# A change to a kernel

A Trainium2 kernel in Tile. Each change is traced through the code before it is run; then its result is given, and at the end why.

## The inputs

From the reference program:

~~~python
D_MODEL = 1024
BATCH = 1
SEQ = 2048
DEPTH = 1
D_INNER = D_MODEL
M_WIDTH = D_INNER // 2
M_HEADS = 4
M_HEAD_DIM = M_WIDTH // M_HEADS
H_WIDTH = D_INNER - M_WIDTH
H_GROUPS = 8
HYENA_ORDER = 2
N_DIR = 2
CHUNK = 128
FILTER_EMB = 33
FILTER_HIDDEN = 64
N_SIN = 3
DECAY_TARGET = 1e-2
FAST_DECAY_PCT = 0.3
SLOW_DECAY_PCT = 1.5
D_FF = 4 * D_MODEL
N_GATE = 2 * N_DIR * M_HEADS
EPS = 1e-6
OFF_MQ = 0
OFF_MK = OFF_MQ + M_WIDTH
OFF_HV = OFF_MK + M_WIDTH
OFF_HX1 = OFF_HV + H_WIDTH
OFF_HX2 = OFF_HX1 + H_WIDTH
N_CONV = OFF_HX2 + H_WIDTH
OFF_MV = N_CONV
OFF_MO = OFF_MV + M_WIDTH
OFF_GATE = OFF_MO + M_WIDTH
N_IN = OFF_GATE + N_GATE
kernel_name = "hybrid_mlstm_hyena_sandwich_block"
_drawn_inputs = setup_inputs
def setup_inputs(seed: int = 0) -> dict:
    key = jax.random.key(seed)
    ks = jax.random.split(key, 32)
    f32 = jnp.float32
    nrm = lambda k, shape, scale: jax.random.normal(k, shape, f32) * scale
    gain = lambda k, n: 1.0 + 0.05 * jax.random.normal(k, (n,), f32)
    i_bias = nrm(ks[6], (M_HEADS,), 0.1)
    f_bias = jnp.linspace(3.0, 6.0, M_HEADS, dtype=f32) + nrm(ks[7], (M_HEADS,), 0.1)
    i_bias_b = nrm(ks[8], (M_HEADS,), 0.1)
    f_bias_b = jnp.linspace(3.0, 6.0, M_HEADS, dtype=f32) + nrm(ks[9], (M_HEADS,), 0.1)
    return {
        "x": jax.random.normal(ks[0], (BATCH, SEQ, D_MODEL), f32),
        "norm_mix_pre": gain(ks[1], D_MODEL),
        "norm_mix_post": gain(ks[2], D_MODEL),
        "norm_mlp_pre": gain(ks[3], D_MODEL),
        "norm_mlp_post": gain(ks[4], D_MODEL),
        "w_in": nrm(ks[5], (D_MODEL, N_IN), D_MODEL ** -0.5),
        "b_gates": jnp.concatenate([i_bias, f_bias, i_bias_b, f_bias_b]),
        "conv_w": nrm(ks[10], (3, N_CONV), 3 ** -0.5),
        "conv_b": nrm(ks[11], (N_CONV,), 0.02),
        "mlstm_norm_w": gain(ks[12], M_WIDTH),
        "hyena_norm_w": gain(ks[13], H_WIDTH),
        "filt_w1": nrm(ks[14], (FILTER_EMB, FILTER_HIDDEN), FILTER_EMB ** -0.5),
        "filt_b1": nrm(ks[15], (FILTER_HIDDEN,), 0.02),
        "filt_w2": nrm(ks[16], (FILTER_HIDDEN, FILTER_HIDDEN), FILTER_HIDDEN ** -0.5),
        "filt_b2": nrm(ks[17], (FILTER_HIDDEN,), 0.02),
        "filt_w3": nrm(ks[18], (FILTER_HIDDEN, FILTER_HIDDEN), FILTER_HIDDEN ** -0.5),
        "filt_b3": nrm(ks[19], (FILTER_HIDDEN,), 0.02),
        "filt_w4": nrm(ks[20], (FILTER_HIDDEN, N_DIR * HYENA_ORDER * H_WIDTH), FILTER_HIDDEN ** -0.5),
        "filt_freq": 1.0 + 0.05 * jax.random.normal(ks[21], (N_SIN, FILTER_HIDDEN), f32),
        "filt_bias": nrm(ks[22], (HYENA_ORDER, H_WIDTH), 0.1),
        "w_out": nrm(ks[23], (D_INNER, D_MODEL), D_INNER ** -0.5),
        "w_mlp_in": nrm(ks[24], (D_MODEL, D_FF), D_MODEL ** -0.5),
        "w_mlp_out": nrm(ks[25], (D_FF, D_MODEL), D_FF ** -0.5),
    }
def setup_inputs(seed=0):
    import zlib
    import numpy as np
    out = dict(_drawn_inputs(seed))
    spreads = {}
    factors = {'filt_bias': 3.608}
    for name, (base, spread) in spreads.items():
        noise = np.random.default_rng([zlib.crc32(name.encode()), seed]).standard_normal(out[name].shape)
        drawn = base * np.exp(spread * noise) if base else spread * noise
        out[name] = __import__('jax').numpy.asarray(drawn.astype(out[name].dtype))
    for name, factor in factors.items():
        out[name] = (out[name] * factor).astype(out[name].dtype)
    return out
~~~

## The kernel

This version passes the check below. Parts that the changes do not touch are left out, as marked.

~~~python
import math
from contextlib import ExitStack
import numpy as np
import concourse.bass as bass
from concourse import mybir
F32 = mybir.dt.float32
F32R = mybir.dt.float32r
AF = mybir.ActivationFunctionType
ALU = mybir.AluOpType
AX = mybir.AxisListType
PSUM = bass.MemoryType.PSUM
DRAM = bass.MemoryType.DRAM
# ... lines 13 to 31 left out
def host_constants():
# ... lines 33 to 43 left out
    s1 = np.zeros((128, 2, 128))
# ... lines 45 to 49 left out
    for b in range(4):
        q, r = slice(b, 128, 4), slice(b * 32, b * 32 + 32)
        s1[q, 0, q] = re
        s1[q, 1, q] = im
# ... lines 54 to 92 left out
    out["c_s1"] = pack(s1, "s1")
# ... lines 94 to 120 left out
class Builder:
# ... lines 122 to 124 left out
    def mm3(self, ps, w, x, first, last):
        pe = self.pe
        if not isinstance(x, tuple):
            pe.matmul(ps, w, x, start=first, stop=last)
            return
        pe.matmul(ps, w[1], x[0], start=first, stop=False)
        pe.matmul(ps, w[0], x[1], start=False, stop=False)
        pe.matmul(ps, w[0], x[0], start=False, stop=last)
# ... lines 133 to 139 left out
    def operand(self, wk, src, name, bufs, eng_lo=None, eng_hi=None, tags=None):
        if name not in SPLIT:
            return src
        tags = tags or ("hi" + name, "lo" + name)
        hi, lo = (wk.tile(list(src.shape), F32R, tag=t, name=t, bufs=n) for t, n in zip(tags, bufs))
        self.split(hi, lo, src, eng_lo, eng_hi)
        return hi, lo
# ... lines 147 to 158 left out
    def parts(self, wk, src, tag, bufs, eng_hi=None, eng_lo=None):
        hi, lo = (wk.tile(list(src.shape), F32R, tag=tag, name=tag, bufs=bufs) for _ in range(2))
# ... lines 161 to 166 left out
    def skew(n, lag, early, late, cost=1.0):
        held = {}
        for i in range(n + lag):
            if i < n:
                held[i] = early(i)
            if i >= lag:
                late(i - lag, held.pop(i - lag))
            yield cost
    @staticmethod
    def drive(work, *leads):
        need = done = 0.0
        for lead in leads:
            for n in lead:
                need += n
                while done < need:
                    n = next(work, None)
# ... lines 183 to 196 left out
    def build(self):
        tc, nc = self.tc, self.nc
        with ExitStack() as c:
# ... lines 200 to 206 left out
            self.small = [cp.tile(shape, F32, name=name) for name, shape in (
                ("st", [128, 2]), ("ms", [128, 2]), ("sr", [8, 16, 2]), ("mr", [8, 17]), ("gm", [128, 1]), ("dc", [128, 1]))]
# ... lines 209 to 225 left out
            with ExitStack() as c2:
# ... lines 227 to 229 left out
                with ExitStack() as c3:
                    for i, _ in enumerate(self.normalise(c3, work)):
# ... lines 232 to 241 left out
            hy, early, late, ms = (c.enter_context(ExitStack()) for _ in range(4))
# ... lines 243 to 247 left out
            with tc.manual_schedule():
                self.drive(work, self.long_conv(hyp, hy, early))
                for _ in work:
# ... lines 251 to 266 left out
            for _ in range(6):
                next(out)
# ... lines 269 to 274 left out
            for _ in out:
# ... lines 276 to 282 left out
    def long_conv(self, pools, hy, early):
# ... lines 284 to 288 left out
        self.mh = [{} for _ in range(4)]
# ... lines 290 to 299 left out
        wk = c.enter_context(tc.tile_pool(name="kwk", bufs=2, side="right"))
        ps = c.enter_context(tc.tile_pool(name="kps", bufs=2, space=PSUM, side="right"))
        yield from self.filter_net(kp, wk, ps, consts)
        yield from self.filter_spectra(kp, wk, ps, c.enter_context(tc.tile_pool(name="kmps", bufs=1, space=PSUM, side="right")))
# ... lines 304 to 343 left out
    def filter_spectra(self, kp, wk, ps, ps2):
# ... lines 345 to 349 left out
        w4 = self.operand(kp, w4f, "w4", (1, 1))
# ... lines 351 to 363 left out
        def filt(i):
# ... lines 365 to 390 left out
            return self.operand(wk, kt, "s1k", (2, 2))
        def spread(i, x):
# ... lines 393 to 395 left out
            if o == 0:
                ew["st"] = wk.tile([128, 2, 512], F32, tag="kst", name="kst", bufs=2)
            st = ew["st"]
            act.copy(st[:, o], p2)
            if o == 1:
                self.load(self.dk.rearrange("j (b h q) o c -> b h j q o c", b=4, h=8)[g % 4][g // 4], st)
        ew = {}
        yield from self.skew(64, 2, filt, spread, 1.4)
    def norm_tile(self, wk, xt, wb, tag, bufs=2):
# ... lines 405 to 419 left out
    def normalise(self, c, conv):
        tc, io = self.tc, self.io
        act, dve = self.act, self.dve
        wk = c.enter_context(tc.tile_pool(name="nwk", bufs=2))
# ... lines 424 to 431 left out
        for p in range(9):
# ... lines 433 to 448 left out
            if p > 0:
                for i in range(2):
                    t = 2 * p - 2 + i
                    self.transpose_split(ps, xs.pop(t), *self.hn[t // 4], 128 * (t % 4), "tp", 3)
                if p % 2 == 0:
                    for _ in range(3):
                        next(conv)
# ... lines 456 to 469 left out
            return w
        return fetch, chunk, 8 // nk
    @staticmethod
    def row_block(chunks, k):
        nk = 8 // len(chunks)
        return tuple(e[:, k % nk, :] for e in chunks[k // nk])
    def hn_tile(self, t, k):
        return tuple(e[:, k, 128 * (t % 4):128 * (t % 4) + 128] for e in self.hn[t // 4])
    def convolved(self, cts, then):
        wk, hn, cw = self.pw, self.hn, self.cw
        pe, dve, act, pool = self.pe, self.dve, self.act, self.pool
        n = 4 * len(cts)
        fetched, weights, pts, ys, sts = {}, {}, {}, {}, {}
        def ahead(c, step):
            if c >= len(cts):
                next(then)
                return
            fetch, chunk, m = self.in_weights(128 * cts[c], 128)
            if step == 0:
                fetched[c] = [fetch(q) for q in range(m)]
            else:
                weights.setdefault(c, []).append(chunk(fetched[c][step - 1]))
        def of(i):
            return cts[i // 4], i % 4
        def block(i, ks):
            ct, b = of(i)
            if ks[0] == 0:
                pts[i] = self.pp.tile([128, 512], F32, tag="pp", name="pt")
            for k in ks:
                self.mm3(pts[i], self.row_block(weights[i // 4], k), (hn[b][0][:, k, :], hn[b][1][:, k, :]), k == 0, k == 7)
        def centre(i):
            ct, b = of(i)
            yc = ys[i] = wk.tile([128, 512], F32, tag="yc", name="yc", bufs=4)
            act.activation(yc, pts[i], AF.Identity, scale=cw[:, ct, 1:2], bias=cw[:, ct, 3:4])
        def sides(i):
            (ct, b), pt, yc = of(i), pts[i], ys[i]
            def add(y, at, p, src, w):
                dve.scalar_tensor_tensor(y[:, at], p[:, src], cw[:, ct, w:w + 1], y[:, at], ALU.mult, ALU.add)
            if b > 0:
                add(ys[i - 1], slice(511, 512), pt, slice(0, 1), 2)
                add(yc, slice(0, 1), pts.pop(i - 1), slice(511, 512), 0)
            add(yc, slice(1, 512), pt, slice(0, 511), 0)
            add(yc, slice(0, 511), pt, slice(1, 512), 2)
            if b == 3:
                pts.pop(i)
        def gated(i):
            if of(i)[0] < 8:
                act.activation(ys[i], ys[i], AF.Silu)
        def turn(i):
            ct, b = of(i)
            if ct < 8:
                return
            pt = sts[i] = self.pp.tile([128, 4, 128], F32, tag="ptt", name="ptt", bufs=1)
            for q in range(4):
                pe.transpose(pt[:, q, :], ys[i][:, 128 * q:128 * q + 128], self.eye)
        def stored(i):
            (ct, b), yc = of(i), ys.pop(i)
            if ct < 8:
                self.load(self.qk[ct // 4][ct % 4][:, 512 * b:512 * b + 512], yc)
                return
            which, cc = (ct - 8) // 4, 128 * (ct % 4)
            st = wk.tile([128, 520], F32, tag="vst", name="vst")[:, 0:512].rearrange("p (q c) -> p q c", q=4)
            act.copy(st, sts.pop(i))
            dst = self.vp[which].rearrange("h (b a) c -> (h b) a c", a=32)
            for e in range(2):
                pool.dma_start(dst[:, 8 * b + e:8 * b + 8:2, cc:cc + 128], st[64 * e:64 * e + 64])
        for step in range(3):
            ahead(0, step)
        for i in range(n + 3):
            live, b = i < n, i % 4
            if live:
                block(i, range(0, 3))
            if 1 <= i <= n:
                centre(i - 1)
            if i >= 3:
                turn(i - 3)
            if live and b == 1:
                ahead(i // 4 + 1, 0)
            yield 2.04 if live else next(then)
            if live:
# ... lines 550 to 562 stand in the diff
    def values_project(self):
        wk, act, dve, N = self.pw, self.act, self.dve, 260
        raws, chunks, pts, sts = {}, {}, {}, {}
        def fetch(g, q):
            raws[g, q] = self.in_weights(2560 + N * g, N)[0](q)
        def chunk(g, q):
            chunks[g, q] = self.in_weights(2560 + N * g, N)[1](raws.pop((g, q)))
        bg = self.cp_bg
        self.load(bg, self.io["b_gates"].partition_broadcast(128))
        order = (3, 0, 1, 2)
        fetch(3, 0)
        fetch(3, 1)
        yield 0.0
        for q in range(2):
            chunk(3, q)
            fetch(3, q + 2)
            yield 0.0
        chunk(3, 2)
        yield 0.0
        chunk(3, 3)
        yield 2.0
        self.gtile = wk.tile([128, 512], F32, tag="yc", name="gtile", bufs=4)
        self.gin = self.gtile[:, 0:256].rearrange("p (k c) -> p k c", k=2)
        gates = self.gates()
        def width(g):
            return 244 if g == 3 else N
        def block(g, t, ks):
            if ks[0] == 0:
                pts[g, t] = self.pp.tile([128, 512], F32, tag="pp", name="pt")[:, 0:N]
            for k in ks:
                self.mm3(pts[g, t], self.hn_tile(t, k), self.row_block([chunks[g, q] for q in range(4)], k), k == 0, k == 7)
        def outputs(g, t):
            pt, n = pts.pop((g, t)), width(g)
            if t % 2 == 0:
                sts[g] = wk.tile([128, 520], F32, tag="vst", name="vst").rearrange("p (u c) -> p u c", u=2)
            st = sts[g][:, t % 2]
            nv = 0 if g > 1 else N - 8 if g == 1 else N
            if nv:
                dve.tensor_copy(st[:, 0:nv], pt[:, 0:nv])
            if nv < n:
                act.activation(st[:, nv:n], pt[:, nv:n], AF.Sigmoid)
            if g == 3:
                for d in range(2):
                    c0 = 8 * d
                    dve.tensor_tensor(self.gin[:, :, 64 * d + (15 - t if d else t):64 * d + 64:16],
                                      pt[:, n + c0:n + c0 + 8].rearrange("p (k h) -> p k h", k=2),
                                      bg[:, c0:c0 + 8].rearrange("p (k h) -> p k h", k=2), ALU.add)
        def stored(g, t):
            if t % 2:
# ... lines 612 to 627 stand in the diff
                fetch(nxt, t // 11)
            if nxt != g and t == 15:
                for q in range(2):
                    chunk(nxt, q)
                    fetch(nxt, q + 2)
                yield 4.0
                for q in range(2, 4):
                    chunk(nxt, q)
# ... lines 636 to 641 stand in the diff
    def gates(self):
        io, dt = self.io, self.dt
        pe, dve, act = self.pe, self.dve, self.act
        st_d = dt([128, 2], "st_d")
        m_d = [dt([8, 16], f"m_d{i}") for i in range(2)]
        de_d = dt([128, 1], "de_d")
        free = [self.gtile[:, 256:384], self.gtile[:, 384:512]]
        for _ in range(3):
            t = self.pw.tile([128, 512], F32, tag="yc", name="gt", bufs=4)
            free += [t[:, 128 * i:128 * i + 128] for i in range(4)]
        st, ms, sr, mr, gm, dc = self.small
        rev, permt, li, lf, e, u, l1, rc, ones, bc, r, cm, mt = free[0:13]
        def bank():
            return self.pp.tile([128, 512], F32, tag="pp", name="pg").rearrange("p (q c) -> p q c", q=4)
        self.load(rev, io["c_rev"])
        self.load(permt, io["c_permt"])
        yield
        for kind, gs in enumerate((li, lf)):
            pt = bank()[:, 0, :]
            pe.matmul(pt[0:64], self.gin[:, kind, 0:64], self.eye, start=True, stop=True)
            pe.matmul(pt[64:128], self.gin[:, kind, 64:128], rev, start=True, stop=True)
            dve.tensor_copy(gs, pt)
        yield
        dve.scalar_tensor_tensor(e, lf, -1.0, lf, ALU.mult, ALU.max)
        act.activation(e, e, AF.Exp, scale=-1.0)
        dve.tensor_scalar(u, e, 1.0, None, ALU.add)
        act.activation(l1, u, AF.Ln)
        yield
        dve.reciprocal(rc, u)
        dve.tensor_scalar(u, u, -1.0, None, ALU.add)
        dve.tensor_tensor(e, e, u, ALU.subtract)
        dve.tensor_tensor(e, e, rc, ALU.mult)
        dve.tensor_tensor(l1, l1, e, ALU.add)
        dve.scalar_tensor_tensor(lf, lf, 0.0, l1, ALU.min, ALU.subtract)
        dve.memset(ones, 1.0)
        dve.tensor_tensor_scan(bc, ones, lf, 0.0, ALU.mult, ALU.add)
        dve.tensor_tensor(r, li, bc, ALU.subtract)
        dve.tensor_tensor_scan(cm, ones, r, -3.0e38, ALU.mult, ALU.max)
        dve.tensor_copy(st[:, 0:1], bc[:, 127:128])
        dve.tensor_tensor(st[:, 1:2], bc[:, 127:128], cm[:, 127:128], ALU.add)
        self.store(st_d, st)
        yield
        yield
        self.load(sr, st_d.rearrange("(a c) e -> a c e", c=16))
        yield
        dve.memset(mr[:, 0:1], 0.0)
        dve.tensor_tensor_scan(mr[:, 1:17], sr[:, :, 0], sr[:, :, 1], 0.0, ALU.add, ALU.max)
        for i in range(2):
            self.store(m_d[i], mr[:, i:i + 16])
        yield
        yield
        for i in range(2):
            self.load(ms[:, i:i + 1], m_d[i].rearrange("a c -> (a c)").unsqueeze(1))
        yield
        tmp, quant = rc, (r, e, u, l1)
        dve.tensor_scalar(mt, cm, ms[:, 0:1], None, ALU.max)
        act.activation(e, mt, AF.Exp, scale=-1.0, bias=ms[:, 0:1])
        dve.tensor_tensor(tmp, bc, mt, ALU.add)
        act.activation(u, tmp, AF.Exp, scale=-1.0)
        dve.tensor_tensor(gm, bc[:, 127:128], ms[:, 1:2], ALU.subtract)
        act.activation(l1, r, AF.Exp, bias=gm)
        dve.tensor_scalar(l1, l1, KSCALE, None, ALU.mult)
        act.activation(dc, gm, AF.Exp, bias=ms[:, 0:1])
        self.store(de_d, dc)
        yield
        yield
        self.load(self.decay, de_d.rearrange("a b -> (a b)").partition_broadcast(128))
        nat = (li, lf, ones, bc, cm)
        for i in range(5):
            pt = bank()[:, 0, :]
            pe.matmul(pt, quant[i] if i < 4 else mt, permt, start=True, stop=True)
            dve.tensor_copy(nat[i], pt)
            yield
        pt = bank()
        for i in range(4):
            pe.matmul(pt[:, i, 0:64], rev, nat[i][:, 64:128], start=True, stop=True)
            dve.tensor_copy(self.qt[:, i, 0:64], nat[i][:, 0:64])
        dve.tensor_copy(self.qt[:, :, 64:128], pt[:, :, 0:64])
        yield
        pt = bank()[:, 0, :]
# ... lines 722 to 731 left out
    def mlstm(self):
# ... lines 733 to 741 left out
        for n in range(64 + LAG):
# ... lines 743 to 747 left out
            steps = [s for s in (2 * ch - 16, 2 * ch - 15) if h < 3 and 0 <= s < 15]
            if n < 64:
                if steps:
                    self.state_step(h + 1, steps[0])
# ... lines 752 to 756 left out
            if len(steps) > 1:
                self.state_step(h + 1, steps[1])
# ... lines 759 to 773 left out
        wk, m = self.mwk if h else self.mearly, self.mh[h]
# ... lines 775 to 785 left out
        m, wk = self.mh[h], self.mearly
# ... lines 787 to 797 left out
    def state_step(self, h, step):
        m, wk, pool = self.mh[h], self.mwk, self.pool
        if step == 0:
            m["st"] = [wk.tile([128, 16, 129], F32, tag=f"st{d}", name=f"st{d}") for d in range(2)]
            pool.memset(m["st"][0][:, 0, :], 0.0)
            pool.memset(m["st"][1][:, 15, :], 0.0)
        v, sts = m["v"], m["st"]
# ... lines 805 to 808 left out
        for d in range(2):
# ... lines 810 to 812 left out
            self.dve.scalar_tensor_tensor(sts[d][:, nxt, :], sts[d][:, ch, :], self.decay[:, col:col + 1], pv[:, d, :],
                                          ALU.mult, ALU.add)
    def weights(self, h, g):
        m, wk, pool = self.mh[h], self.mwk, self.pool
# ... lines 817 to 828 left out
        m, wk, pe, act = self.mh[h], self.mwk, self.pe, self.act
# ... lines 830 to 842 left out
    def values(self, h, ch):
# ... lines 844 to 849 left out
        for d in range(2):
            pe.matmul(pa[:, d, :], qs[:, d, 128 * i:128 * i + 128], m["st"][d][:, ch, :], start=True, stop=False)
# ... lines 852 to 858 left out
        def first():
            act.activation(hs[:, i, :], pa[:, 0, 0:128], AF.Copy, scale=den[:, 0:1])
        def quotients():
            dve.scalar_tensor_tensor(hs[:, i, :], pa[:, 1, 0:128], den[:, 1:2], hs[:, i, :], ALU.mult, ALU.add)
        def stored():
            self.store(self.ym[:, 128 * h:128 * h + 128].rearrange("(c p) d -> p c d", p=128)[:, 4 * g:4 * g + 4], hs)
        work = [denominators, first, quotients] + ([None, stored] if i == 3 else [])
        self.later += [(self.now + t, f) for t, f in enumerate(work) if f]
    def hyena(self, pools):
        nc, io, tc, dt = self.nc, self.io, self.tc, self.dt
        pe, dve, act, pool = self.pe, self.dve, self.act, self.pool
        wk, ps = pools
# ... lines 871 to 890 left out
        def pair():
            return wk.tile([128, 2, 512], F32, tag="st", name="st", bufs=2)
        def short(dtype=F32):
            return wk.tile([128, 512], dtype, tag="z", name="z", bufs=4)
        def first(o, h, s1, x):
            st, dst = pair(), d1[o].rearrange("j (b h r) c -> h j b r c", b=4, h=16)[h]
            pts = []
            for r in range(2):
                pts.append(bank("p1"))
                self.mm3(pts[r], s1[r], x, True, True)
                yield
            act.copy(st[:, 0], pts[0])
            dve.tensor_copy(st[:, 1], pts[1])
            self.store(dst, st)
        x = [raw(self.tile_rows(0, h)) for h in range(4)]
        s1, y = constant("c_s1"), {0: parts(x[0])}
        self.load(self.s1i, io["c_s1i"])
        yield 8.0
        for h in range(16):
# ... lines 910 to 913 left out
            for _ in first(0, h, s1, y.pop(h)):
                yield 1.2
        for o in range(2):
            kd, rd, c2, ci, kk, zz, pu = ({} for _ in range(7))
# ... lines 918 to 928 left out
            def spectrum(j):
                pk = bank("pk")
                self.mm3(pk, c2[j], kd.pop(j), True, True)
                return pk
            def kept(j, pk):
                kk[j] = short()
                act.copy(kk[j], pk)
                if j == 0:
                    kk["n"] = pair()[64:65, 0, :]
                    act.copy(kk["n"], pk[64:65])
                    dve.memset(kk[j][64:65], 0.0)
            def product(j):
                k, p = kk.pop(j), pu.pop(j)
                z = zz[j] = short()
                dve.tensor_tensor(z[0:64], p[0:64], k[0:64], ALU.mult)
                dve.tensor_tensor(z[64:128], p[0:64], k[64:128], ALU.mult)
                dve.scalar_tensor_tensor(p[0:64], p[64:128], -1.0, k[64:128], ALU.mult, ALU.mult)
                if j == 0:
                    dve.tensor_tensor(kk["n"], p[64:65], kk["n"], ALU.mult)
                dve.tensor_tensor(p[64:128], p[64:128], k[0:64], ALU.mult)
                if j == 0:
                    dve.tensor_copy(p[64:65], kk["n"])
                dve.tensor_tensor(z, z, p, ALU.add)
            for j in range(2):
                kernel_loads(j)
                data_loads(j)
            yield 12.0
            prepare(0)
            kernel_loads(2)
            data_loads(2)
            yield 1.0
            for j in range(34):
                if j + 1 < 32:
                    prepare(j + 1)
                if j < 32:
                    pk = spectrum(j)
                    yield 1.3
                    kept(j, pk)
                if j >= 2:
                    e = j % 2
                    if e == 0:
                        so = pair()
                    pi = self.pp.tile([128, 512], F32, tag="ptt", name="pi", bufs=1)
                    pe.matmul(pi, ci.pop(j - 2), zz.pop(j - 2), start=True, stop=True)
                    yield 1.3
                if j < 32:
                    pu[j] = bank("pu")
                    self.mm3(pu[j], c2.pop(j), rd.pop(j), True, True)
                if j >= 2:
                    act.copy(so[:, e], pi)
                    if e == 1:
                        self.store(d2[o].rearrange("k (b j) c -> k b j c", b=4)[:, :, j - 3:j - 1, :], so)
                if j + 3 < 32:
                    kernel_loads(j + 3)
                    data_loads(j + 3)
                if j < 31 or j == 31:
                    ci[j] = wk.tile([128, 128], F32, tag="ci", name="ci", bufs=3)
                    self.load(ci[j], io["c_s2i"][j])
                yield 1.3
                if j < 32:
                    product(j)
            if o == 1:
                self.d2 = d2[1]
                return
            s1i, s1 = constant("c_s1i"), constant("c_s1")
            x, y, xg, zt = {}, {}, {}, {}
            def gate_loads(h):
                x[h] = [raw(d2[o][2 * h + r]) for r in range(2)]
                xg[h] = raw(self.tile_rows(1, h))
            def operand(h, r):
                if h < 16:
                    y.setdefault(h, []).append(parts(x[h][r], eng=(pool, dve)[r]))
            gate_loads(0)
            gate_loads(1)
            yield 12.0
            operand(0, 0)
            operand(0, 1)
            yield 2.0
            for h in range(17):
                if h < 16:
                    py = bank("py")
                    for r in range(2):
                        self.mm3(py, s1i[r], y[h][r], r == 0, r == 1)
                    y.pop(h)
                    yield 1.0
# ... lines 1014 to 1025 stand in the diff
        ss = wk.tile([128, 2], F32, tag=tag + "ss", name="pss")
        for e in range(2):
            junk = wk.tile([128, 512], F32, tag="junk", name="junk", bufs=1) if tmp[e] is src[e] else tmp[e]
            self.act.activation(junk, src[e], AF.Square, accum_out=ss[:, e:e + 1])
        s1 = wk.tile([128, 1], F32, tag=tag + "s1", name="ps1")
        self.dve.tensor_tensor(s1, ss[:, 0:1], ss[:, 1:2], ALU.add)
        r = self.rstd(wk, s1, D, 1, tag)
        for e in range(2):
            cs = slice(512 * e, 512 * e + 512)
            self.dve.scalar_tensor_tensor(tmp[e], src[e], r, wb[:, cs], ALU.mult, ALU.mult)
            self.pool.tensor_tensor(res[:, cs], tmp[e], res[:, cs], ALU.add)
    def rows(self, ap, h):
        return ap.rearrange("(a h b) c -> h a b c", a=32, h=16)[h]
    def tile_rows(self, i, h):
        return self.vp[i][h].rearrange("(b a) c -> a b c", a=32)
    def gate_loads(self, h, rd, xg):
        self.load(rd, self.d2[2 * h:2 * h + 2].rearrange("r p c -> p r c"))
        self.load(xg, self.tile_rows(2, h))
    def loads_ahead(self, i):
        ahead, tile = self.ahead, self.mearly.tile
        if i == 0:
            self.gate_loads(0, *ahead["gate", 0])
        elif i < 5:
            self.load(ahead[3 + i], self.io["w_out"][128 * (3 + i):128 * (4 + i), :])
        elif i == 5:
            for k, tag in ((0, "k"), (2, "q")):
                t = tile([128, 2, D], F32, tag=tag, name="wfa")
                ahead[k], ahead[k + 1] = t[:, 0], t[:, 1]
            t = tile([128, 3, 512], F32, tag="v", name="rda")
            ahead["gate", 1] = t[:, 0:2], t[:, 2]
            self.gate_loads(1, *ahead["gate", 1])
        else:
            self.load(ahead[i - 6], self.io["w_out"][128 * (i - 6):128 * (i - 5), :])
    def gated(self, wk, py, rd, xg, zt):
        for r in range(2):
            self.pe.matmul(py, self.s1i[:, r], rd[:, r, :], start=r == 0, stop=r == 1)
        self.dve.tensor_tensor(zt, py, xg, ALU.mult)
    def group_norm(self, wk, y, tmp, n):
        self.act.activation(tmp, y, AF.Square)
        ss = wk.tile([128, 512 // n], F32, tag=f"ss{n}", name="gss")
        self.dve.tensor_reduce(ss, tmp.rearrange("p (g c) -> p g c", c=n), AX.X, ALU.add)
        r = self.rstd(wk, ss, n, 512 // n, f"gr{n}")
        yg = y.rearrange("p (g c) -> p g c", c=n)
        self.pool.tensor_tensor(yg, yg, r.unsqueeze(2).to_broadcast([128, 512 // n, n]), ALU.mult)
    def turn_split(self, pt, src, y):
        pt = pt.rearrange("p (q c) -> p q c", q=4)
        for q in range(4):
            self.pe.transpose(pt[:, q, :], src[:, 128 * q:128 * q + 128], self.eye)
        self.split(y[0], y[1], pt)
    def first_gate(self, step):
        (rd, xg), y = self.ahead["gate", 0], self.ahead["y"]
        if step == 0:
            self.gated(self.op, self.mps.tile([128, 512], F32, tag="m", name="py"), rd, xg, xg)
        elif step == 1:
            self.group_norm(self.op, xg, rd[:, 0, :], 64)
        else:
            self.turn_split(self.mps.tile([128, 512], F32, tag="m", name="pty"), xg, y)
    def out_proj(self, c):
        tc, io = self.tc, self.io
        pe, dve, act, pool = self.pe, self.dve, self.act, self.pool
        wp = c.enter_context(tc.tile_pool(name="owp", bufs=1))
        wk = c.enter_context(tc.tile_pool(name="owk", bufs=2))
        ps = c.enter_context(tc.tile_pool(name="opt", bufs=3, space=PSUM, side="right"))
        pp = c.enter_context(tc.tile_pool(name="opo", bufs=3, space=PSUM, side="right"))
        wo = [wp.tile([128, 8, D], F32R, name=f"wo{e}") for e in range(2)]
        wb = wp.tile([128, D], F32, name="wbo")
        ss1 = wp.tile([128, 16], F32, name="ss1")
        r1 = wp.tile([128, 16], F32, name="r1")
        yw, ahead = self.yw, self.ahead
        def scratch(name):
            return wk.tile([128, D], F32, tag="x1", name=name, bufs=3)
        def weight(k):
            wf = ahead.pop(k)
            act.activation(wo[0][:, k, :], wf, AF.Copy, scale=yw[:, k:k + 1])
            dve.scalar_tensor_tensor(wo[1][:, k, :], wf, yw[:, k:k + 1], wo[0][:, k, :].bitcast(F32),
                                     ALU.mult, ALU.subtract)
        def gate(h):
            if h == 1:
                rd, xg = ahead.pop(("gate", 1))
            else:
# ... lines 1106 to 1108 left out
            zt = wk.tile([128, 512], F32, tag="yz", name="yz")
            self.gated(wk, ps.tile([128, 512], F32, tag="tp", name="py", bufs=3), rd, xg, zt)
            self.group_norm(wk, zt, xg, 64)
            return zt
# ... lines 1113 to 1142 left out
        def turn_out(h, xn):
# ... lines 1144 to 1158 left out
            ev = turned_even.pop(h // 2)
            b11, b21, b12, b22 = ev[:, 0:4, :], ev[:, 4:8, :], xv[:, 0:4, :], xv[:, 4:8, :]
            ta, tb = (self.cb.tile([128, 2, 4, 128], F32, tag="cb", name="tb", bufs=9) for _ in range(2))
# ... lines 1162 to 1178 left out
        yz[1] = turned(zs.pop(1), "yhz")
# ... lines 1180 to 1190 left out
        for i in range(18):
            with tc.manual_schedule(engines={mybir.EngineType.PE,mybir.EngineType.DVE,mybir.EngineType.Activation}):
                if i == 0:
# ... lines 1194 to 1196 left out
                    ym[1] = turned(ys.pop(1), "yhm")
# ... lines 1198 to 1200 left out
                if 0 < i < 15:
                    yz[i + 1] = turned(zs.pop(i + 1), "yhz")
# ... lines 1203 to 1209 left out
                if 0 < i < 15:
                    ym[i + 1] = turned(ys.pop(i + 1), "yhm")
# ... lines 1212 to 1215 left out
                if 2 <= i:
                    turn_out(i - 2, xns.pop(i - 2))
                if i < 16:
                    part(pos[i], 1, ym[i], 0)
                    xns[i] = finish(i, pos.pop(i))
            if i > 10:
                next(staged, None)
            yield
        for _ in staged:
# ... lines 1225 to 1229 left out
    def up_weights(self, s, raw, s12):
# ... lines 1231 to 1236 left out
        cbs = [[self.part_tile([128, 4, 256]) for _ in range(2)] for _ in range(2)]
        cs = [self.part_tile([128, 2, 4, 128]) for _ in range(2)]
# ... lines 1239 to 1261 left out
    def first_operands(self, scratch):
        def tile():
            return scratch("hr").rearrange("p (k c) -> p k c", k=2)
# ... lines 1265 to 1268 left out
        raw = [scratch("wr").rearrange("p (k f) -> p k f", k=4) for _ in range(2)]
        g = self.up_weights(0, raw, scratch("ws").rearrange("p (i k f) -> p i k f", i=2, k=4))
        next(g)
        yield
        self.w1_first = next(g)
        yield
    def mlp(self):
        tc, io = self.tc, self.io
        pe, dve, act, pool = self.pe, self.dve, self.act, self.pool
        with ExitStack() as c:
            hp = c.enter_context(tc.tile_pool(name="hmq", bufs=1))
            mk = self.mk = c.enter_context(tc.tile_pool(name="mmk", bufs=1))
# ... lines 1281 to 1296 left out
            for _ in down:
                pass
    def up(self, ring, next_bank, down):
# ... lines 1300 to 1304 left out
        def weights(s):
            raw = [ring((128, 4, 256), 1) for _ in range(2)]
            g = self.up_weights(s % 16, raw, ring((128, 2, 4, 128), 1))
            next(g)
# ... lines 1309 to 1318 left out
        for s in range(n):
            half, turn = s // 16, s == 15
            ga = self.ga[s % 16, half]
            gt = [ring((128, 2, 512), 0) for _ in range(2)]
            (c11, c12), (c21, c22) = [[t[:, b] for b in range(2)] for t in gt]
            for i in (1, 2, 6, 5, 7, 4, 3):
# ... lines 1325 to 1330 left out
                elif i == 2:
                    p2 = pt
                    if s + 1 < n:
                        w1 = next(nxt)
# ... lines 1335 to 1351 left out
                else:
                    add(c12, pt, c12)
                    square(c12)
                    st, s4 = ring((128, 2, 512), 0), self.mk.tile([128, 512], F32, tag="mc", name="m4")
                    add(st[:, 0], c12, c22)
                    dve.tensor_tensor(c12, c11, c12, ALU.subtract)
                    dve.tensor_tensor(st[:, 1], st[:, 0], c11, ALU.subtract)
                    dve.tensor_tensor(s4, c21, st[:, 1], ALU.subtract)
                    self.store(ga[:, 0:2, :], gt[0])
                    self.store(ga[:, 4:6, :], st)
# ... lines 1362 to 1364 left out
                if s == n - 1 and i in (2, 7):
                    next(down)
            w = w1
    def down(self, ring, next_bank):
# ... lines 1369 to 1372 left out
        steps = [(i, hs, s) for i, hs in ((1, both), (7, both), (6, both), (4, both), (2, both), (5, both), (3, (0,)), (3, (1,)))
                 for s in range(16)]
        FETCH, PREP, LAST = 5, 2, 4
        N = len(steps)
# ... lines 1377 to 1379 left out
        def fetch(n):
            i, hs, s = steps[n]
# ... lines 1382 to 1398 left out
        def prep(n):
            i, hs, s = steps[n]
            a, b = raw.pop(n)
# ... lines 1402 to 1404 left out
            else:
                if len(hs) == 2:
                    ap = [self.part_tile([128, 2, 512]) for _ in range(2)]
# ... lines 1408 to 1447 left out
        def products(n, ts):
            i, hs, s = steps[n]
# ... lines 1450 to 1468 left out
        def row(r, m):
# ... lines 1470 to 1472 left out
            last = h == 1 and b == 0
            own = []
            def square(e):
                act.activation(junk, c[e], AF.Square, accum_out=ss[:, e:e + 1])
                cs = slice(512 * e, 512 * e + 512)
                if last and e:
# ... lines 1479 to 1485 left out
            def sums():
                for e in range(2):
                    cs = slice(512 * e, 512 * e + 512)
                    dve.scalar_tensor_tensor(xts[r][:, cs], own[0] if last and e else c[e], own[-1], xts[r][:, cs],
                                             ALU.mult, ALU.add)
            def store():
                (self.load if last else self.store)(self.rows(self.out[0], r), xts[r])
            if last:
# ... lines 1494 to 1511 left out
        for n in range(N):
            if n + FETCH < N:
                raw[n + FETCH] = fetch(n + FETCH)
            if n < N - LAST:
# ... lines 1516 to 1518 left out
                parts.pop(n)
            for f in later.pop(n, ()):
                f()
            if n == N - LAST:
# ... lines 1523 to 1525 left out
                for k in range(n + 1, N + 1):
                    for f in later.pop(k, ()):
# ... lines 1528 to 1553 left out
~~~

## The check

Each version is built for the chip and then run in the instruction-level simulator with its race detector on. The run must end, and the outputs must be finite and agree with the reference within bounds. A version can fail by a data race, a semaphore race, a deadlock, NaN or inf, wrong values, a read of memory that it has not written, or a refusal by the build. The simulator fills memory that was never written with NaN and refuses most reads of bytes that still belong to an earlier tile. Tile gives a tile its slot at its first write; tiles of one tag take their slots in the order in which the code first writes them, while other ready work may be reordered; a deadlock over slots is found when the kernel is built. The race detector takes semaphore waits and drains, with what follows from them, as order. Queue order serves between TensorE's matmuls and transposes, except in the row-tile case below; on another engine it does not order a compute instruction's write after an earlier compute instruction's read, whatever the distance. It also counts as data races, when nothing orders them, two engines on one PSUM bank and 32-partition quadrant, reads included; two matmuls from different row tiles of one tiling mode into one bank and quadrant; and two Pool instructions in which different Q7 cores both read or both write the same 16 partitions, the cores being counted from each operand's start partition. A wait on an engine's compute instruction covers its earlier compute instructions. Most reads of SBUF or PSUM bytes last written under another tensor's name are refused, padding included.

## Change 1, to the kernel above

~~~diff
--- before.py
+++ after.py
@@ -550,13 +550,13 @@
                 block(i, range(3, 6))
             if 1 <= i <= n:
                 sides(i - 1)
-            if i >= 3:
-                stored(i - 3)
             if live and b > 1:
                 ahead(i // 4 + 1, b - 1)
             yield 2.04 if live else next(then)
             if live:
                 block(i, range(6, 8))
+            if i >= 3:
+                stored(i - 3)
             if 2 <= i <= n + 1:
                 gated(i - 2)
             yield 1.36 if i < n - 1 else 1.36 * live + next(then)
@@ -612,16 +612,16 @@
                 n = width(g)
                 self.load(self.vo[128 * t - 128:128 * t + 128, N * g:N * g + n].rearrange("(u p) c -> p u c", p=128),
                           sts[g][:, :, 0:n])
-        last, steps = None, [(g, t) for g in order for t in range(16)]
+        before, last, steps = None, None, [(g, t) for g in order for t in range(16)]
         for i, (g, t) in enumerate(steps):
             block(g, t, range(0, 4))
             if last:
                 outputs(*last)
             yield 1.4
             block(g, t, range(4, 8))
-            if last:
-                stored(*last)
-            last = g, t
+            if before:
+                stored(*before)
+            before, last = last, (g, t)
             yield 1.4
             nxt = steps[min(i + 7, len(steps) - 1)][0]
             if nxt != g and t in (9, 11):
@@ -636,6 +636,7 @@
             if i >= 18 and i % 2 == 0:
                 next(gates, None)
         outputs(*last)
+        stored(*before)
         stored(*last)
         for _ in gates:
             pass
@@ -1014,12 +1015,17 @@
                     z = short()
                     dve.tensor_tensor(z, py, xg.pop(h).bitcast(F32), ALU.mult)
                 operand(h + 1, 0)
+                if h >= 1:
+                    f = first(1, h - 1, s1, zt.pop(h - 1))
+                    next(f)
+                    yield 1.0
                 if h < 16:
                     zt[h] = parts(z, short(F32R), dve)
+                operand(h + 1, 1)
                 if h >= 1:
-                    for _ in first(1, h - 1, s1, zt.pop(h - 1)):
-                        yield 1.0
-                operand(h + 1, 1)
+                    next(f)
+                    yield 1.0
+                    next(f, None)
                 if h + 2 < 16:
                     gate_loads(h + 2)
     def post(self, wk, src, wb, tmp, res, tag):
~~~

### Trace

1. Hunks in diff order.
   - `convolved`: `stored(i - 3)` moves past one yield and past `block(i, range(6, 8))`. It touches tag `ptt` (PSUM, bufs=1), tags `vst` and `yc`, and DRAM `vp`/`qk`.
   - `values_project` loop: a new variable `before` makes `stored` run one step later. It touches tag `vst`, the dictionary `sts` keyed by `g`, and DRAM `vo`.
   - `values_project` tail: `stored(*before)` is added ahead of `stored(*last)`.
   - `hyena` gate loop: `first(1, h - 1, ...)` is advanced by hand. Its first matmul group comes before `zt[h] = parts(...)`, and `operand(h + 1, 1)` comes before its second. Tags `z` and `st` and bank `p1` are involved.

2. `convolved`, live trips. At i=3, `turn(0)` writes `ptt` if ct is at least 8. Yields 2.04 and 2.04 now pass before `act.copy(st, sts.pop(i))`. The next `turn(1)` is at i=4, after `stored(0)` in program order, so the single slot changes hands in order. For `yc`, `centre(i - 1)` allocates while ys[i-2] and ys[i-3] are live. That is three tiles in four buffers, and `stored(i - 3)` still precedes `centre(i)`. `gated(i - 2)` touches ys[i-2], not the popped one.

3. Does the extra yield let `pi` in `hyena`, also tag `ptt` with bufs=1, be first written between `turn` and `stored`? One yield already lay between them, now there are two. The work list and its order are left out, so the overlap with the second stage cannot be placed. The same holds for whether a load of `vp` could be emitted before its store. This stays open as a small risk.

4. `convolved`, the non-live trips i=n to n+2, draw from `then`. If `then` is `values_project` from its start, count its yields. `ahead` takes 1 to 3 at the last ct, i=n-1 ends with 4, i=n takes 5 to 7, i=n+1 takes 8 to 10, and i=n+2 takes 11 to 13. The fifth is `yield 2.0`. The eighth runs `outputs(3, 0)` and the twelfth runs `outputs(3, 2)`. `stored(n-1)` now falls between 12 and 13. If ct is at least 8 there, it wants a `vst` slot. The store for the (3,0)/(3,1) pair is meant to come at 13, which is emitted directly after it on a DMA queue with only PE work between. No cycle is visible in those lines. Which columns come last is not printed.

5. `values_project` loop, by hand, order starting at g=3.
   - i=0: `block(3,0)`. last=None, before=None. At the end before=None, last=(3,0).
   - i=1: `outputs(3,0)`: t is even, so `sts[g] = wk.tile([128, 520], ...)` makes tile T0, and u=0 is written. before is None, so nothing is stored. Then before=(3,0), last=(3,1).
   - i=2: `outputs(3,1)` writes u=1 of T0. `stored(3,0)` does nothing, since `if t % 2` fails. Then before=(3,1), last=(3,2).
   - i=3: `outputs(3,2)`: t is even, so `sts[3]` is rebound to a new tile T1. `st = sts[g][:, t % 2]` is u=0 only. For g=3, nv=0 and n=244, so `act.activation(st[:, nv:n], ...)` writes columns 0 to 243 of u=0. Then `stored(3,1)` runs.

6. What does `stored(3,1)` read? The printed body is `self.load(self.vo[128 * t - 128:128 * t + 128, ...], sts[g][:, :, 0:n])`. The lookup is by `g` alone, at call time, so it finds T1 and not T0. It reads both u=0 and u=1, each 244 columns. The u=1 half, fp32 columns 260 to 503 of the 520, is first written by `outputs(3,3)` at i=4, after this read in program order. In the version before, `outputs(*last)` at i=2 and `stored(*last)` at i=2 both used (3,1), so the rebinding at i=3 came after the store. Now nothing closes the gap.

7. Could dependency tracking rescue it? Tile orders accesses as written: the DMA read of T1 waits for the u=0 write, and the u=1 write in `outputs(3,3)` waits for the read. The bytes of T1's u=1 are therefore either never written or left by an earlier `vst` tile (T0 or the convolution's `st`) in that slot. Both are reads the simulator refuses or fills with NaN. T0's finished contents never reach `vo`.

8. Middle trip, i=10: `outputs(3,9)`, an odd t, completes the tile of pair 8/9, and `stored(3,8)` does nothing. At i=11, `outputs(3,10)` rebinds `sts[3]`, and `stored(3,9)` again reads a half-filled tile. Group boundary: at i=17 `outputs(0,0)` binds `sts[0]`, and `stored(3,15)` finds the right `sts[3]`. So t=15 of each group is right, while t=1, 3, ..., 13 are wrong.

9. Tail: the last loop trip leaves before=(2,14), last=(2,15). `outputs(2,15)` completes the pair, `stored(2,14)` does nothing and `stored(2,15)` is right. The tail is sound.

10. `hyena`: `first` has two yields and then its copies. The new code calls `next(f)`, `next(f)`, `next(f, None)`: matmuls r=0, matmuls r=1, copies and store. No part is dropped. At h=0 the `h >= 1` branches are skipped. At h=16, `operand(17, 1)` does nothing and `f` finishes on `zt.pop(15)`. Tag `z`: `z` and the `short(F32R)` of h together with those of h-1 are at most four tiles in four buffers. `zt[h-1]` was already held past `zt[h]`'s creation. `y[h+1]` gains its second part before r=1 of `first`, and that part depends on `x`, not on `first`. The body of `parts` in `hyena` is not printed, and no fault shows in the printed lines.

11. Weighing: the only certain fault is in step 6. It occurs on every schedule, at the first odd t stored, long before any output is compared. The open points about `ptt` and `vp` are only possible. Slots do not clearly form a cycle, since T0 needs no later reader and frees after its writes. The forecast is a refused read of the unwritten u=1 half of the `vst` tile.

Verdict before the run: it reads memory that it has not written, or goes out of bounds (chance of passing: 3 in 100).

### Result

The version read memory that it had not written, or went out of bounds.

~~~text
RuntimeError: Attempt to read data for sbuf tensor vst_7011 (id: 1090) accessed memory that's potentially conflicting with
  - vst_4331 (line 531, 
~~~

## Trying a fix

Step 6 found this fault and step 7 the older bytes: vst_7011 (id 1090) is read, and by its tag fits T1. In vst_4331 (line 531), `convolved`'s `st`, lie the older bytes. The message is cut there. Each pair needs its own key.

~~~diff
--- before.py
+++ after.py
@@ -595,6 +595,6 @@
             pt, n = pts.pop((g, t)), width(g)
             if t % 2 == 0:
-                sts[g] = wk.tile([128, 520], F32, tag="vst", name="vst").rearrange("p (u c) -> p u c", u=2)
-            st = sts[g][:, t % 2]
+                sts[g, t // 2] = wk.tile([128, 520], F32, tag="vst", name="vst").rearrange("p (u c) -> p u c", u=2)
+            st = sts[g, t // 2][:, t % 2]
             nv = 0 if g > 1 else N - 8 if g == 1 else N
             if nv:
@@ -612,5 +612,5 @@
                 n = width(g)
                 self.load(self.vo[128 * t - 128:128 * t + 128, N * g:N * g + n].rearrange("(u p) c -> p u c", p=128),
-                          sts[g][:, :, 0:n])
+                          sts.pop((g, t // 2))[:, :, 0:n])
         before, last, steps = None, None, [(g, t) for g in order for t in range(16)]
         for i, (g, t) in enumerate(steps):
~~~

With a key per pair, `stored(3, 1)` reads T0, whose halves `outputs(3, 0)` and `outputs(3, 1)` wrote; the delay stays. Two `vst` tiles now overlap for one step. Leftover convolution bytes in T1 point to at least two slots, and T0's store precedes `outputs(3, 4)`. A convolution tile wanting a third slot between yields 12 and 13 could wait, but T0's store does not depend on it. A pass is likely; the `ptt` order remains the smaller risk. Chance of passing: 85 in 100.

The patched version passed the check.

The run confirms the key per pair: each store finds its own finished tile, and the read is accepted. The patch cures the fault and adds no order of its own; the moved `stored(i - 3)`, the one-step delay and the split `first` stay. No hunk was tested alone, and the patched version was not run on a chip. The number of `vst` slots stands in a left-out line; the try inferred at least two from the message. The printed lines show no second lookup that outlives its key.

## Why change 1 failed

A dictionary lookup is made when the code is traced, so a store reads whatever tile its key names at that moment. `sts` was keyed by `g`, while a tile serves one pair of t values. The check's rule against reading bytes of an earlier tile then decides the case.

Before the change, `stored(*last)` ran in the same trip as `outputs(*last)`, ahead of the next rebinding.

A chip would be harmed (not run): for t = 1, 3, ..., 13 of each group, `vo` would receive the next pair's first half in the wrong rows and stale bytes beside it.

The trace in hindsight. The verdict before the run was right. Steps 5 and 6 decided it, and step 7 named the convolution's `st` as a possible old owner, which line 531 bears out. The thirteen draws from `then`, the half-tile columns, the group boundary at i=17 and the tail hold on recount. Steps 3, 4 and 10 rested partly on left-out lines. The patched version keeps every moved line of the change, so its pass settles their open doubts about `ptt`, `vp`, the `vst` slots and tag `z` for the check, not for the chip.

To carry over. When a change delays a consumer by a pipeline step, check that the key by which it finds its tile still names the same tile after the producer's next trip, especially where one tile collects two trips.
